# A change to a kernel

A Trainium2 kernel in raw Bass. Each change is traced through the code before it is run; then its result is given, and at the end why.

## The inputs

From the reference program:

~~~python
D_MODEL = 2048
BATCH = 1
SEQ = 256
DEPTH = 1
PLE_DIM = 256
GDN_HEADS = 8
GDN_DK = 128
GDN_DV = 128
GDN_CONV = 4
GDN_CHUNK = 64
MOBA_HEADS = 8
MOBA_DH = 128
MOBA_BLOCK = 256
MOBA_TOPK = 3
MOBA_Q_BLOCK = 64
D_FF = -(-8 * D_MODEL // (3 * 256)) * 256
RMS_EPS = 1e-6
GDN_QK_W = GDN_HEADS * GDN_DK
GDN_V_W = GDN_HEADS * GDN_DV
MOBA_W = MOBA_HEADS * MOBA_DH
MIX_W = GDN_V_W + MOBA_W
IN_SPLITS = (GDN_QK_W, GDN_QK_W, GDN_V_W, GDN_V_W, GDN_HEADS, GDN_HEADS, MOBA_W, MOBA_W, MOBA_W)
IN_W = sum(IN_SPLITS)
CONV_W = 2 * GDN_QK_W + GDN_V_W
kernel_name = "hybrid_gdn_moba_parallel_heads"
_drawn_inputs = setup_inputs
def setup_inputs(seed: int = 0) -> dict:
    key = jax.random.key(seed)
    ks = jax.random.split(key, 20)
    f32 = jnp.float32
    nrm = lambda k, shape, s: jax.random.normal(k, shape, f32) * s
    gain = lambda k, shape: 1.0 + 0.02 * jax.random.normal(k, shape, f32)
    dt = jnp.exp(jax.random.uniform(ks[6], (DEPTH, GDN_HEADS), f32, np.log(1e-3), np.log(1e-1)))
    return {
        "x": jax.random.normal(ks[0], (BATCH, SEQ, D_MODEL), f32),
        "p": jax.random.normal(ks[1], (DEPTH, BATCH, SEQ, PLE_DIM), f32),
        "attn_norm": gain(ks[2], (DEPTH, D_MODEL)),
        "w_in": nrm(ks[3], (DEPTH, D_MODEL, IN_W), D_MODEL ** -0.5),
        "conv_w": nrm(ks[4], (DEPTH, CONV_W, GDN_CONV), GDN_CONV ** -0.5),
        "A_log": jnp.log(jax.random.uniform(ks[5], (DEPTH, GDN_HEADS), f32, 1.0, 16.0)),
        "dt_bias": dt + jnp.log(-jnp.expm1(-dt)),
        "gdn_norm": gain(ks[7], (DEPTH, GDN_DV)),
        "q_norm": gain(ks[8], (DEPTH, MOBA_DH)),
        "k_norm": gain(ks[9], (DEPTH, MOBA_DH)),
        "w_o": nrm(ks[10], (DEPTH, MIX_W, D_MODEL), MIX_W ** -0.5),
        "ffn_norm": gain(ks[11], (DEPTH, D_MODEL)),
        "w_gate": nrm(ks[12], (DEPTH, D_MODEL, D_FF), D_MODEL ** -0.5),
        "w_up": nrm(ks[13], (DEPTH, D_MODEL, D_FF), D_MODEL ** -0.5),
        "w_down": nrm(ks[14], (DEPTH, D_FF, D_MODEL), D_FF ** -0.5),
        "ple_norm": gain(ks[15], (DEPTH, D_MODEL)),
        "w_ple_gate": nrm(ks[16], (DEPTH, D_MODEL, D_MODEL), D_MODEL ** -0.5),
        "w_ple_proj": nrm(ks[17], (DEPTH, PLE_DIM, D_MODEL), PLE_DIM ** -0.5),
    }
def setup_inputs(seed=0):
    import zlib
    import numpy as np
    out = dict(_drawn_inputs(seed))
    spreads = {}
    factors = {'attn_norm': 4.014,
     'gdn_norm': 7.059,
     'q_norm': 8.0,
     'k_norm': 8.0,
     'ffn_norm': 12.793,
     'ple_norm': 200.0,
     'p': 8.0,
     'w_ple_gate': 8.0,
     'w_ple_proj': 8.0}
    for name, (base, spread) in spreads.items():
        noise = np.random.default_rng([zlib.crc32(name.encode()), seed]).standard_normal(out[name].shape)
        drawn = base * np.exp(spread * noise) if base else spread * noise
        out[name] = __import__('jax').numpy.asarray(drawn.astype(out[name].dtype))
    for name, factor in factors.items():
        out[name] = (out[name] * factor).astype(out[name].dtype)
    return out
~~~

## The kernel

This version passes the check below. Parts that the changes do not touch are left out, as marked.

~~~python
from contextlib import ExitStack
import concourse.bass as bass
from concourse import mybir
ALU = mybir.AluOpType
ACT = mybir.ActivationFunctionType
AX_X = mybir.AxisListType.X
F32 = mybir.dt.float32
F32R = mybir.dt.float32r
P = 128
TOK = 256
NT = TOK // P
D = 2048
KT = D // P
CB = 512
FF = 5632
HEADS = 8
HG = 4
PLE = 256
CONV = 4
EPS = 1e-6
BANKS = 4
RING = 4
KU = 2
LEAD = 3
CHAN = 3 * HEADS
C_Z, C_BA, C_MOBA = 3 * HEADS * P, 4 * HEADS * P, 4 * HEADS * P + 2 * HEADS
LEVELS = 7
NEG = -1e30
UPB = KT // KU
U_QKV, B_QKV = 0, 0
U_Z, B_Z = U_QKV + 6 * UPB, 6
U_MIX, B_MIX = U_Z + 2 * UPB, 8
U_WO, B_WO = U_MIX + 6 * UPB, 14
FF_A, FF_B = 6, 5
U_GUA, B_GUA = U_WO + 4 * UPB, 18
U_DA, B_DA = U_GUA + FF_A * 2 * UPB, B_GUA + 2 * FF_A
U_GUB, B_GUB = U_DA + 4 * (FF_A * 4 // KU), B_DA + 4
U_DB, B_DB = U_GUB + FF_B * 2 * UPB, B_GUB + 2 * FF_B
U_PP, B_PP = U_DB + 4 * (FF_B * 4 // KU), B_DB + 4
U_PG, B_PG = U_PP + 4, B_PP + 4
UNITS = U_PG + 4 * UPB
assert not any(u % RING for u in (U_QKV, U_Z, U_MIX, U_WO, U_GUA, U_DA, U_GUB, U_DB, U_PP, U_PG))
QKV_BLOCKS = [(kind, half) for half in range(2) for kind in range(3)]
H2 = P // 2
SPLIT_STEPS = {f"{n}{l}" for n in "YZ" for l in range(1, LEVELS - 1)} | {f"TT{LEVELS - 2}"}
TWO_BANKS = SPLIT_STEPS | {"ct"}
LATER = {"c1": "ct", "c0": "ct", "cs": "ct", "cm": "ct", "o_s": "o", "o_n": "o", "m_sq": "mT", "m_n": "mT", "sx": "sc", "sn": "sc"}
def chunk_steps(b):
    steps = ["q_tok", "k_tok", "gcrow", "v_tok", "rest", "gramQ", "gramA", "rest"]
    for l in range(1, LEVELS - 1):
        steps += [f"Y{l}", f"Z{l}"]
    steps += [f"TT{LEVELS - 2}", f"Y{LEVELS - 1}", "ZT"]
    if b % 2:
        steps += ["ks", "u", "qs", "o", "rest", "o_s", "rest", "o_n", "rest", "ogT"]
    else:
        steps += ["u", "S", "o", "rest", "o_s", "rest", "rest", "o_n", "rest", "ogT"]
    return [(s, b) for s in steps]
# ... lines 58 to 115 left out
                last_read[i] = position[{"ct": ("cs", b), "baT": ("ct", 1)}.get(s, (s, b))]
    banks.update({(s, b): banks[LATER[s], b] for s, b in order if s in LATER})
    return first, at, banks
LAST_PIECES = ((0, 0, CB), (1, 0, CB // 2), (1, CB // 2, CB))
def build(nc, A):
    FIRST, AT, BANK_OF = plan()
    with ExitStack() as ctx:
        place = [16512]
        def sb(name, shape, dtype=F32, at=None):
            size = 4
            for n in shape[1:]:
                size *= n
            where = place[0] if at is None else at
            if at is None:
                place[0] += (size + 31) // 32 * 32
            return nc.alloc_sbuf_tensor_at(name, shape, dtype, offset=where)
        def sem(name):
            return ctx.enter_context(nc.semaphore(name))
        def bank(name):
            return ctx.enter_context(nc.psum_tensor(name, [P, CB], F32))
        xT_hi = sb("xT_hi", [P, KT, TOK], F32R)
        xT_lo = sb("xT_lo", [P, KT, TOK], F32R)
        raw = [sb(f"raw{i}", [P, KU, CB]) for i in range(RING)]
        w_hi = [sb(f"w_hi{i}", [P, KU, CB], F32R) for i in range(RING)]
        w_lo = [sb(f"w_lo{i}", [P, KU, CB], F32R) for i in range(RING)]
        mix = place[0]
        KIB = 1024
# ... lines 143 to 149 left out
        G = [{n: sb(f"{n}{c}", [P, HG, P], at=mix + (40 + 12 * c + 2 * i) * KIB) for i, n in enumerate(names)}
# ... lines 151 to 166 left out
        row_a = sb("row_a", [KT, P], at=mix + 28 * KIB)
# ... lines 168 to 184 left out
        ident = sb("ident", [P, P])
        triu = sb("triu", [P, P])
        ones = sb("ones", [P, P])
# ... lines 188 to 192 left out
        NROW = 3 * KT + 3
        rows = sb("rows", [NROW - KT, P])
        gains = sb("gains", [P, NROW + 2])
        G_ATTN, G_FFN, G_PLE, G_GDN, G_Q, G_K = 0, KT, 2 * KT, 3 * KT, 3 * KT + 1, 3 * KT + 2
        G_QS, G_OG = NROW, NROW + 1
# ... lines 198 to 204 left out
        half = sb("half", [P, 2 * HEADS])
# ... lines 206 to 214 left out
        h_s, h_ms, h_rs = ([sb(f"{n}{i}", [P, NT]) for i in range(2)] for n in ("h_s", "h_ms", "h_rs"))
        pair = [[bank(f"pair{i}{t}") for t in range(2)] for i in range(2)]
        bg = [bank(f"bg{i}") for i in range(BANKS)]
        raw_landed = [sem(f"raw_landed{i}") for i in range(RING)]
        hi_ready, lo_ready, unit_used = sem("hi_ready"), sem("lo_ready"), sem("unit_used")
        pair_free = [sem("pair_free0"), sem("pair_free1")]
        bank_full = [sem(f"bank_full{i}") for i in range(BANKS)]
        bank_free = [sem(f"bank_free{i}") for i in range(BANKS)]
        x_landed, p_landed, attn_landed = [sem(f"x_landed{q}") for q in range(4)], sem("p_landed"), sem("attn_landed")
        small_landed, rows_landed, ba_landed = sem("small_landed"), sem("rows_landed"), sem("ba_landed")
        masks_ready, consts_ready, out_landed = sem("masks_ready"), sem("consts_ready"), sem("out_landed")
        x_sq, x_rstd, ba_scaled = [sem("x_sq0"), sem("x_sq1")], sem("x_rstd"), sem("ba_scaled")
        taps_landed = sem("taps_landed")
        k0_hi, k0_lo = sem("k0_hi"), sem("k0_lo")
        gain_s, x_hi, p_hi, ba_hi, ba_lo = sem("gain_s"), sem("x_hi"), sem("p_hi"), sem("ba_hi"), sem("ba_lo")
        tap3, taps, conv_done = sem("tap3"), sem("taps"), sem("conv_done")
        beta_ready, dt_dve, dt_act, g_ready, egc_ready = (
            sem(n) for n in ("beta_ready", "dt_dve", "dt_act", "g_ready", "egc_ready"))
# ... lines 233 to 247 left out
        def where(step):
            i, use = BANK_OF[step]
            return bg[i], i, use
        def wait_full(eng, step):
            _, i, use = where(step)
            eng.wait_ge(bank_full[i], use + 1)
        def wait_read(eng, step):
            _, i, use = where(step)
            eng.wait_ge(bank_free[i], use + 1)
        def read_out(step, instruction):
            instruction.then_inc(bank_free[where(step)[1]], 1)
        def halves(ap):
            return ap[:, 0:HG * H2].rearrange("p (h n) -> p h n", h=HG)
        def over_heads_half(ap):
            return ap.unsqueeze(1).to_broadcast([P, HG, H2])
        def wait_full_both(eng, step, b):
            wait_full(eng, (step, b))
            wait_full(eng, (step + "+", b))
        def heads(ap):
            return ap.rearrange("p (h n) -> p h n", h=HG)
        def over_cols(ap):
            return ap.unsqueeze(2).to_broadcast([P, HG, P])
        def over_heads(ap):
            return ap.unsqueeze(1).to_broadcast([P, HG, P])
        def wait_block(eng, last_unit):
            eng.wait_ge(unit_used, last_unit + 1)
        def wait_pair_read(eng, block):
            eng.wait_ge(pair_free[block % 2], 2 * (block // 2 + 1))
# ... lines 276 to 282 left out
        x_d = A["x"][0].rearrange("(t p) n -> p t n", p=P)
# ... lines 284 to 286 left out
        def _(sp):
            def load(u, j, w, k, col):
                if not isinstance(u, int) or u >= RING:
                    sp.wait_ge(lo_ready, u - (RING - 1))
                sp.dma_start(raw[j % RING][:], w[:, k:k + KU, bass.ds(col, CB)]).then_inc(raw_landed[j % RING], 16)
            def load_x(q):
                cs = slice(q * CB, (q + 1) * CB)
                sp.dma_start(h[:, :, cs], x_d[:, :, cs]).then_inc(x_landed[q], 16)
            sp.dma_start(row_a[:], A["attn_norm"][0].rearrange("(k p) -> k p", p=P)).then_inc(attn_landed, 16)
            load_x(0)
            for j in range(6 * UPB):
                kind, half = QKV_BLOCKS[j // UPB]
                load(U_QKV + j, j, w_in, KU * (j % UPB), kind * HEADS * P + half * CB)
                if j in (1, 2, 3):
                    load_x(j)
                if j == 3:
                    sp.dma_start(tap_rows[:], A["conv_w"][0].rearrange("(m p) j -> m (p j)", p=P)).then_inc(taps_landed, 16)
                    sp.dma_start(rows[0:KT, :], A["ffn_norm"][0].rearrange("(k p) -> k p", p=P)).then_inc(rows_landed, 16)
                    sp.dma_start(rows[KT:2 * KT, :], A["ple_norm"][0].rearrange("(k p) -> k p", p=P)).then_inc(rows_landed, 16)
                    for i, n in enumerate(("gdn_norm", "q_norm", "k_norm")):
                        sp.dma_start(rows[2 * KT + i:2 * KT + i + 1, :], A[n]).then_inc(rows_landed, 16)
                if j == 4:
                    sp.dma_start(wba_raw[:], w_in[:, :, C_BA:C_MOBA]).then_inc(ba_landed, 16)
                if j == 6:
                    sp.dma_start(a_log[:], A["A_log"].to_broadcast([P, HEADS])).then_inc(small_landed, 16)
                    sp.dma_start(dt_b[:], A["dt_bias"].to_broadcast([P, HEADS])).then_inc(small_landed, 16)
                if j == 8:
                    sp.dma_start(p_in[:], A["p"][0, 0].rearrange("(t p) n -> p t n", p=P)).then_inc(p_landed, 16)
            for j in range(2 * UPB):
                load(U_Z + j, j, w_in, KU * (j % UPB), C_Z + j // UPB * CB)
            with sp.Fori(0, 3) as i:
                for j in range(2 * UPB):
                    load(i * (2 * UPB) + (U_MIX + j), j, w_in, KU * (j % UPB), i * (2 * CB) + (C_MOBA + j // UPB * CB))
            for b in range(4):
                for j in range(UPB):
                    load(U_WO + b * UPB + j, j, w_o, KU * j, b * CB)
            for u0, u1, n, at in ((U_GUA, U_DA, FF_A, 0), (U_GUB, U_DB, FF_B, FF_A)):
                with sp.Fori(0, n) as i:
                    for j in range(2 * UPB):
                        w = w_gate if j < UPB else w_up
                        load(i * (2 * UPB) + (u0 + j), j, w, KU * (j % UPB), i * CB + at * CB)
                per = n * 4 // KU
                with sp.Fori(0, 2) as i:
                    for j in range(2 * per):
                        load(i * (2 * per) + (u1 + j), j, w_down, at * 4 + KU * (j % per),
                             i * (2 * CB) + j // per * CB)
            for b in range(4):
                load(U_PP + b, b, w_pp, 0, b * CB)
            with sp.Fori(0, 2) as i:
                for j in range(2 * UPB):
                    load(i * (2 * UPB) + (U_PG + j), j, w_pg, KU * (j % UPB), i * (2 * CB) + j // UPB * CB)
            for b in range(3):
                sp.wait_ge(out_ready, NT * (b + 1))
                sp.dma_start(out_d[:, :, b * CB:(b + 1) * CB], h[:, :, b * CB:(b + 1) * CB]).then_inc(out_landed, 16)
            for n, (t, lo, up) in enumerate(LAST_PIECES):
                sp.wait_ge(out_ready, NT * 3 + n + 1)
                sp.dma_start(out_d[:, t, 3 * CB + lo:3 * CB + up], h[:, t, 3 * CB + lo:3 * CB + up]).then_inc(out_landed, 16)
            sp.wait_ge(out_landed, 16 * (3 + len(LAST_PIECES)))
        @block.gpsimd
        def _(pool):
            g = nc.gpsimd
            n = 0
            def mask(ins):
                nonlocal n
                n += 1
                ins.then_inc(masks_ready, 1)
                pool.wait_ge(masks_ready, n)
            mask(g.memset(half[:], -0.5))
            mask(g.memset(root[:], 0.5))
            mask(g.memset(ones[:], 1.0))
            mask(g.memset(ident[:], 0.0))
            g.affine_select(out=ident[:], in_=ident[:], compare_op=ALU.not_equal, fill=1.0, base=0,
                            pattern=[[-1, P]], channel_multiplier=1).then_inc(consts_ready, 1)
            def rstd(out, mid, ss, scale, eps, done, count):
                g.tensor_scalar(mid, ss, scale, eps, ALU.mult, ALU.add).then_inc(done, 1)
                pool.wait_ge(done, 2 * count + 1)
                g.tensor_tensor(out, mid, half[:, 0:mid.shape[1]], ALU.pow).then_inc(done, 1)
            mask(g.affine_select(out=triu[:], in_=ones[:], compare_op=ALU.is_ge, fill=0.0, base=0,
                                 pattern=[[1, P]], channel_multiplier=-1))
# ... lines 366 to 389 left out
            def post(step, b):
                c, hg = b % 2, b // 2
                B = G[c]
                hs = slice(HG * hg, HG * hg + HG)
                if step == "k_tok":
                    pool.wait_ge(k_mean, b + 1)
                    g.tensor_tensor(k_len[c][:], k_ms[c][:], root[:, 0:HG], ALU.pow).then_inc(len_ready, 1)
                    pool.wait_ge(fac_ready, 2 * (b + 1))
                    pool.wait_ge(q_sum, b + 1)
                    g.tensor_tensor(B["T"][:], over_heads(triu[:]), over_cols(k_fac[c][:]),
                                    ALU.mult).then_inc(ftri_ready, 1)
                elif step == "gcrow":
                    pool.wait_ge(exp_ready, b + 1)
                    pool.wait_ge(ftri_ready, b + 1)
                    g.tensor_tensor(B["Y"][:], B["Y"][:], B["T"][:], ALU.mult).then_inc(decay_ready, 1)
                    if not c:
                        wait_read(pool, ("k_tok", b))
                        pool.wait_ge(decay_ready, b + 1)
                        g.tensor_tensor(B["KD"][:], B["KD"][:], B["Y"][:, :, P - 1:P].to_broadcast([P, HG, P]),
                                        ALU.mult).then_inc(kd_ready, 1)
                elif step == "m_sq":
                    pool.wait_ge(m_mean, b + 1)
                    g.tensor_tensor(m_rs[c][:], m_ms[c][:], half[:, 0:HG], ALU.pow).then_inc(m_rstd, 1)
                elif step == "o_s":
                    pool.wait_ge(o_sum, 2 * (b + 1))
                    g.tensor_tensor(o_rs[c][:], o_ms[c][:], half[:, 0:HG], ALU.pow).then_inc(o_rstd, 1)
# ... lines 416 to 431 left out
        def _(pe):
            mm, tp = nc.tensor.matmul, nc.tensor.transpose
            def use(u):
                pe.wait_ge(lo_ready, u + 1)
            def k_tile(j, kk, hi, lo, banks, first, last):
                wh, wl = w_hi[j % RING][:, kk, :], w_lo[j % RING][:, kk, :]
                for t in range(NT):
                    ts = slice(t * P, t * P + P)
                    mm(banks[t][:], hi[:, ts], wh, start=first, stop=False)
                    mm(banks[t][:], hi[:, ts], wl, start=False, stop=False)
                    m = mm(banks[t][:], lo[:, ts], wh, start=False, stop=last)
                return m
            def k_tile_ba(k, bk):
                o = bk[0:2 * HEADS, 0:TOK]
                mm(o, wba_hi[:, k, :], xT_hi[:, k, :], start=(k == 0), stop=False)
                mm(o, wba_lo[:, k, :], xT_hi[:, k, :], start=False, stop=False)
                return mm(o, wba_hi[:, k, :], xT_lo[:, k, :], start=False, stop=(k == KT - 1))
            def burst(s):
# ... lines 450 to 477 left out
                if step == "gains":
                    pe.wait_ge(rows_landed if b else attn_landed, 16 * 5 if b else 16)
                    if b:
                        last = tp(bk[:, 0:NROW - KT], rows[:], ident[0:NROW - KT, 0:NROW - KT])
                    else:
                        pe.wait_ge(consts_ready, 1)
                        last = tp(bk[:, 0:KT], row_a[:], ident[0:KT, 0:KT])
                elif step in ("x", "hA", "hB"):
                    if step == "x":
                        pe.wait_ge(x_landed[b // 2], 16)
                    elif b % 2 == 0:
                        block = (B_WO if step == "hA" else B_DB) + b // 2
                        wait_pair_read(pe, block)
                    for kk in range(2):
                        for t in range(NT):
                            k = 2 * b + kk
                            last = tp(bk[:, kk * TOK + t * P:kk * TOK + t * P + P], h[:, t, k * P:(k + 1) * P], ident[:])
                elif step == "p":
                    pe.wait_ge(p_landed, 16)
                    for kk in range(2):
                        for t in range(NT):
# ... lines 499 to 554 left out
            def delta(step, b, bh, B, c, hg):
# ... lines 556 to 616 left out
                return last
            def warm_up(count):
                for _ in range(count):
                    mm(pair[1][1][:, 0:P], ones[:], ones[:], start=True, stop=True)
            pe.wait_ge(masks_ready, 3)
            warm_up(5)
            burst(("gains", 0))
            warm_up(3)
            burst(("x", 0))
            burst(("x", 1))
            warm_up(6)
            for n in range(6):
                if n >= 2:
                    wait_pair_read(pe, B_QKV + n - 2)
# ... lines 631 to 633 left out
                    pe.wait_ge(bank_free[i], use_n)
                for j in range(UPB):
                    u = U_QKV + n * UPB + j
                    if u:
                        use(u)
                    for kk in range(KU):
                        k = KU * j + kk
                        if n == 0 and kk == 0:
                            wait_read(pe, ("x", j))
                        if u == 0:
                            pe.wait_ge(lo_ready if kk else k0_lo, 1)
                        last = k_tile(j, kk, xT_hi[:, k, :], xT_lo[:, k, :], pair[n % 2], k == 0, k == KT - 1)
                        if kk == KU - 1:
                            last.then_inc(unit_used, 1)
# ... lines 648 to 672 left out
            def mixed(b, k):
                if b == 0 and k in (0, HG):
                    for c in range(2):
                        wait_read(pe, ("ogT", k // HG * 2 + c))
                if b == 0 and k >= HEADS:
                    wait_read(pe, ("pv", k - HEADS))
                if k < HEADS:
                    return og_hi[:, k, :], og_lo[:, k, :]
                return om_hi[:, k - HEADS, :], om_lo[:, k - HEADS, :]
            straight(U_WO, B_WO, 4, UPB, mixed)
            def turn_act():
                for q in range(2):
                    for kk in range(2):
                        for t in range(NT):
                            cs = slice((2 * q + kk) * P, (2 * q + kk + 1) * P)
                            m = tp(bg[q][:, kk * TOK + t * P:kk * TOK + t * P + P], act_s[t][:, cs], ident[:])
                    m.then_inc(ff_full[q], 1)
# ... lines 690 to 713 left out
                def turn_last():
                    pe.wait_ge(pair_free[1], bd)
                    turn_act()
                def activations(b, k):
                    if b == 0 and k in (0, 4 * (n - 1)):
                        for q in range(2):
                            pe.wait_ge(ff_free[q], n0 + (n if k else n - 1))
                    return actT_hi[:, k, :], actT_lo[:, k, :]
                straight(ud, bd, 4, n * 4 // KU, activations, turn_last)
            def normed(b, k):
                if b == 0 and k in (0, 12):
                    for g in (range(6) if k == 0 else (6, 7)):
                        wait_read(pe, ("hB", g))
                return xT_hi[:, k, :], xT_lo[:, k, :]
# ... lines 728 to 750 left out
        @block.scalar
        def _(act):
            f = nc.scalar.activation
            act.wait_ge(masks_ready, 1)
            f(warm[:], half[:, 0:1], ACT.Square)
            def split(u, j):
                act.wait_ge(raw_landed[j % RING], (u - j % RING) * (16 // RING) + 16)
                if not isinstance(u, int) or u >= RING:
                    act.wait_ge(unit_used, u - (RING - 1))
                f(w_hi[j % RING][:], raw[j % RING][:], ACT.Copy).then_inc(hi_ready, 1)
            def post(step, b):
                bk, i, use_n = where((step, b))
                bh = heads(bk[:])
                c, hg = b % 2, b // 2
                ts = slice(c * P, c * P + P)
                B = G[c]
# ... lines 767 to 772 left out
                elif step == "gains":
                    wait_full(act, s)
                    f(gains[:, KT:NROW], bk[:, 0:NROW - KT], ACT.Copy).then_inc(gain_s, 1)
                    f(gains[:, G_OG:G_OG + 1], bk[:, G_GDN - KT:G_GDN - KT + 1], ACT.Copy,
                      scale=float(P) ** 0.5).then_inc(gain_s, 1)
# ... lines 778 to 780 left out
                elif step in ("x", "hA", "hB"):
                    col = {"x": G_ATTN, "hA": G_FFN, "hB": G_PLE}[step]
                    wait_full(act, s)
                    for kk in range(2):
                        k = 2 * b + kk
                        f(xT_hi[:, k, :], bk[:, kk * TOK:(kk + 1) * TOK], ACT.Copy,
                          scale=gains[:, col + k:col + k + 1]).then_inc(x_hi, 1)
                elif step == "p":
                    wait_full(act, s)
                    f(pT_hi[:].rearrange("p k n -> p (k n)"), bk[:], ACT.Copy).then_inc(p_hi, 1)
                elif step == "taps":
                    wait_full(act, s)
# ... lines 793 to 807 left out
                    wait_full(act, s)
                    f(sc["egc"][:], bk[:, 0:2 * HEADS].rearrange("p (t n) -> p t n", t=NT), ACT.Exp).then_inc(egc_ready, 1)
                elif step == "ct":
                    kind, half = QKV_BLOCKS[b]
                    if b:
                        act.wait_ge(conv_done, 2 * b)
                    else:
                        wait_read(act, ("taps", 0))
                    for m in range(4):
                        t0 = kind * HEADS + 4 * half + m
                        key = ("ct+" if m > 1 else "ct", b)
                        if m % 2 == 0:
                            wait_full(act, key)
                        cs = slice(m % 2 * TOK, (m % 2 + 1) * TOK)
                        f(mn[m // 2][:, cs], where(key)[0][:, cs], ACT.Copy,
                          scale=convw[:, t0 * CONV + CONV - 1:t0 * CONV + CONV]).then_inc(tap3, 1)
                elif step == "cs":
                    for q in range(2):
# ... lines 826 to 886 left out
                elif step == "pv":
                    wait_full(act, s)
                    f(om_hi[:, b, :], bk[:, 0:TOK], ACT.Copy).then_inc(om_hi_ready, 1)
            def pp_end(b):
                wait_block(act, U_PP + b)
                for t in range(NT):
                    f(pp[:, t, b * CB:(b + 1) * CB], pair[(B_PP + b) % 2][t][:], ACT.Copy).then_inc(pair_free[(B_PP + b) % 2], 1)
            def x_square(q):
                act.wait_ge(x_landed[2 * q], 16)
                act.wait_ge(x_landed[2 * q + 1], 16)
                cs = slice(q * (D // 2), (q + 1) * (D // 2))
                f(x_junk[:, cs], h[:, 0, cs], ACT.Square, scale=float(D) ** -0.5,
                  accum_out=x_half[0][:, q:q + 1]).then_inc(x_sq[0], 1)
            post("gains", 0)
            post("x", 0)
            post("x", 1)
            act.wait_ge(raw_landed[0], 16)
            f(w_hi[0][:, 0, :], raw[0][:, 0, :], ACT.Copy).then_inc(k0_hi, 1)
            f(w_hi[0][:, 1, :], raw[0][:, 1, :], ACT.Copy).then_inc(hi_ready, 1)
            split(1, 1)
            def qkv_end(n):
                wait_block(act, U_QKV + n * UPB + UPB - 1)
                if n == 0:
                    act.wait_ge(x_rstd, 4)
                for t in range(NT):
                    f(tq[t][:], pair[n % 2][t][:], ACT.Copy, scale=x_rs[:, t:t + 1]).then_inc(pair_free[n % 2], 1)
            def z_end(b):
                wait_block(act, U_Z + (b + 1) * UPB - 1)
                if b:
                    wait_pair_read(act, B_Z + b - 1)
                else:
                    act.wait_ge(conv_done, 12)
                for t in range(NT):
                    f(sq[t][:], pair[(B_Z + b) % 2][t][:], ACT.Sigmoid, scale=x_rs[:, t:t + 1]).then_inc(z_sig, 1)
            for n in range(6):
                for j in range(UPB):
# ... lines 923 to 927 left out
                    for k in range(2):
                        for s in AT[u][k]:
                            post(*s)
                    if n == 0 and j == UPB - 1:
                        act.wait_ge(ba_landed, 16)
                        f(wba_hi[:], wba_raw[:], ACT.Copy).then_inc(ba_hi, 1)
                    if n == 2 and j in (1, 5):
                        post("ba" if j == 1 else "gc", 0)
# ... lines 936 to 938 left out
            def mix_end(b):
                wait_block(act, U_MIX + b * UPB + UPB - 1)
                n = B_MIX + b
                for t in range(NT):
                    f(mv[:, t, (b - 4) * CB:(b - 3) * CB], pair[n % 2][t][:], ACT.Copy,
                      scale=x_rs[:, t:t + 1]).then_inc(pair_free[n % 2], 1)
            def res_end(last_unit, i, n):
                wait_block(act, last_unit)
                bno = (B_WO if i == 0 else B_DB) + n
                wait_pair_read(act, bno)
                for t in range(NT):
                    f(junk[:], h[:, t, n * CB:(n + 1) * CB], ACT.Square, accum_out=h_ss[i][:, t, n:n + 1]).then_inc(h_sq, 1)
                    act.wait_ge(h_sq, 8 * i + 2 * n + t + 1)
# ... lines 952 to 962 left out
            def turned(n, kt):
                for q in range(2):
                    act.wait_ge(ff_full[q], n + 1)
                    act.wait_ge(h_rstd, 2)
                    f(actT_hi[:, bass.ds(kt + 2 * q, 2), :], bg[q][:].rearrange("p (k n) -> p k n", k=2),
                      ACT.Copy).then_inc(act_hi_ready, 1)
# ... lines 969 to 1028 left out
        def _(dve):
            v = nc.vector
            def split(u, j):
                dve.wait_ge(hi_ready, u + 1)
                v.tensor_tensor(w_lo[j % RING][:], raw[j % RING][:], w_hi[j % RING][:].bitcast(F32),
                                ALU.subtract).then_inc(lo_ready, 1)
            hi_base = {"x": 0, "hA": KT, "hB": 2 * KT}
            def flip(out, tile):
                return v.transpose(out[:].rearrange("p h n -> p (h n)"), tile[:].rearrange("p h n -> p (h n)"))
            def post(step, b):
                bk, i, use_n = where((step, b))
                bh = heads(bk[:])
                c, hg = b % 2, b // 2
                ts = slice(c * P, c * P + P)
                B = G[c]
                hs = slice(HG * hg, HG * hg + HG)
                s = (step, b)
                if step in ("x", "hA", "hB"):
                    col = {"x": G_ATTN, "hA": G_FFN, "hB": G_PLE}[step]
                    dve.wait_ge(x_hi, hi_base[step] + 2 * b + 2)
                    for kk in range(2):
                        k = 2 * b + kk
                        m = v.scalar_tensor_tensor(out=xT_lo[:, k, :], in0=bk[:, kk * TOK:(kk + 1) * TOK],
                                                   scalar=gains[:, col + k:col + k + 1],
                                                   in1=xT_hi[:, k, :].bitcast(F32), op0=ALU.mult, op1=ALU.subtract)
                    read_out(s, m)
                elif step == "p":
                    dve.wait_ge(p_hi, 1)
                    read_out(s, v.tensor_tensor(pT_lo[:].rearrange("p k n -> p (k n)"), bk[:],
# ... lines 1058 to 1082 left out
                    read_out(s, v.tensor_copy(sc["gc"][:], bk[:, 0:2 * HEADS].rearrange("p (t n) -> p t n", t=NT)))
                elif step in ("ct", "c1", "c0"):
                    tap = {"ct": 2, "c1": 1, "c0": 0}[step]
                    kind, half = QKV_BLOCKS[b]
                    sh = CONV - 1 - tap
                    for m in range(4):
                        t0 = kind * HEADS + 4 * half + m
                        if tap == 2:
                            dve.wait_ge(tap3, b * 4 + (m // 2 * 2 + 2))
                        else:
# ... lines 1093 to 1095 left out
                        v.scalar_tensor_tensor(out=o, in0=src, scalar=convw[:, t0 * CONV + tap:t0 * CONV + tap + 1], in1=o,
                                               op0=ALU.mult, op1=ALU.add).then_inc(taps, 1)
                elif step == "cm":
                    kind, half = QKV_BLOCKS[b]
                    for q in range(2):
                        wait_read(dve, ("ct+" if q else "ct", b))
                        t0 = kind * HEADS + 4 * half + 2 * q
                        v.tensor_tensor(ch[:, t0:t0 + 2, :], mn[q][:].rearrange("p (m n) -> p m n", m=2),
                                        sq[q][:].rearrange("p (m n) -> p m n", m=2), ALU.mult).then_inc(conv_done, 1)
                elif step == "q_tok":
# ... lines 1106 to 1225 left out
                elif step == "sn":
# ... lines 1227 to 1230 left out
                    v.tensor_scalar(o[:, 0:P], o[:, 0:P], inv[:, 0:1], None, ALU.mult)
                    v.tensor_scalar(o[:, P:3 * P], o[:, P:3 * P], inv[:, 1:2], None, ALU.mult).then_inc(p_ready, 1)
                elif step == "pv":
                    dve.wait_ge(om_hi_ready, b + 1)
                    read_out(s, v.tensor_tensor(om_lo[:, b, :], bk[:, 0:TOK], om_hi[:, b, :].bitcast(F32), ALU.subtract))
            post("x", 0)
            post("x", 1)
            def x_square(q):
                dve.wait_ge(x_landed[2 * q], 16)
                dve.wait_ge(x_landed[2 * q + 1], 16)
                cs = slice(q * (D // 2), (q + 1) * (D // 2))
                v.tensor_tensor_reduce(x_junk2[:, cs], h[:, 1, cs], h[:, 1, cs], 1.0 / D, 0.0, ALU.mult, ALU.add,
                                       x_half[1][:, q:q + 1]).then_inc(x_sq[1], 1)
            dve.wait_ge(k0_hi, 1)
            v.tensor_tensor(w_lo[0][:, 0, :], raw[0][:, 0, :], w_hi[0][:, 0, :].bitcast(F32), ALU.subtract).then_inc(k0_lo, 1)
            dve.wait_ge(hi_ready, 1)
            v.tensor_tensor(w_lo[0][:, 1, :], raw[0][:, 1, :], w_hi[0][:, 1, :].bitcast(F32), ALU.subtract).then_inc(lo_ready, 1)
            split(1, 1)
            def z_end(b):
                for t in range(NT):
                    dve.wait_ge(z_sig, 2 * b + t + 1)
                    v.scalar_tensor_tensor(out=zg[:, t, b * CB:(b + 1) * CB], in0=pair[(B_Z + b) % 2][t][:],
                                           scalar=x_rs[:, t:t + 1], in1=sq[t][:], op0=ALU.mult,
                                           op1=ALU.mult).then_inc(pair_free[(B_Z + b) % 2], 1)
            for n in range(6):
                for j in range(UPB):
# ... lines 1257 to 1261 left out
                    for k in range(2):
                        for s in AT[u][k]:
                            post(*s)
                    if n == 0 and j == UPB - 1:
                        dve.wait_ge(ba_hi, 1)
                        v.tensor_tensor(wba_lo[:], wba_raw[:], wba_hi[:].bitcast(F32), ALU.subtract).then_inc(ba_lo, 1)
                    if n == 2 and j in (1, 5):
                        post("ba" if j == 1 else "gc", 0)
            def res_end(last_unit, i, n):
                wait_block(dve, last_unit)
                bno = (B_WO if i == 0 else B_DB) + n
                for t in range(NT):
                    o = h[:, t, n * CB:(n + 1) * CB]
                    v.tensor_tensor(o, o, pair[bno % 2][t][:], ALU.add).then_inc(pair_free[bno % 2], 1)
                if n == 3:
                    dve.wait_ge(h_sq, 8 * (i + 1))
                    v.reduce_sum(h_s[i][:], h_ss[i][:], AX_X).then_inc(h_sum, 1)
# ... lines 1279 to 1287 left out
            def turned(n, kt):
                for q in range(2):
                    dve.wait_ge(act_hi_ready, n * 2 + (q + 1))
                    ks = bass.ds(kt + 2 * q, 2)
                    v.tensor_tensor(actT_lo[:, ks, :], bg[q][:].rearrange("p (k n) -> p k n", k=2),
                                    actT_hi[:, ks, :].bitcast(F32), ALU.subtract).then_inc(ff_free[q], 1)
# ... lines 1294 to 1356 left out
_INS = ["x", "p", "attn_norm", "w_in", "conv_w", "A_log", "dt_bias", "gdn_norm", "q_norm", "k_norm",
        "w_o", "ffn_norm", "w_gate", "w_up", "w_down", "ple_norm", "w_ple_gate", "w_ple_proj"]
def kernel(**inputs):
# ... lines 1360 to 1365 left out
    for name in _INS:
        a = _np.ascontiguousarray(inputs[name])
        arrays[f"in_{name}_dram"] = a
        args[name] = nc.dram_tensor(f"in_{name}_dram", a.shape, _mybir.dt.from_np(a.dtype), kind="ExternalInput").ap()
    args["out"] = nc.dram_tensor("out_0_dram", (1, TOK, D), _mybir.dt.float32, kind="ExternalOutput").ap()
# ... lines 1371 to 1374 left out
~~~

## The check

Each version is built for the chip and then run in the instruction-level simulator with its race detector on. The run must end, and the outputs must be finite and agree with the reference within bounds. A version can fail by a data race, a semaphore race, a deadlock, NaN or inf, wrong values, a read of memory that it has not written, or a refusal by the build. The simulator fills memory that was never written with NaN and refuses most reads of bytes that still belong to an earlier tile.

## Change 1, to the kernel above

~~~diff
--- before.py
+++ after.py
@@ -116,6 +116,8 @@
                 last_read[i] = position[{"ct": ("cs", b), "baT": ("ct", 1)}.get(s, (s, b))]
     banks.update({(s, b): banks[LATER[s], b] for s, b in order if s in LATER})
     return first, at, banks
+X_PIECES = ((0, CB // 2), (CB // 2, CB), (CB, 2 * CB), (2 * CB, 3 * CB), (3 * CB, D))
+X_PIECE_OF = (0, 1, 2, 2, 3, 3, 4, 4)
 LAST_PIECES = ((0, 0, CB), (1, 0, CB // 2), (1, CB // 2, CB))
 def build(nc, A):
     FIRST, AT, BANK_OF = plan()
@@ -220,12 +222,13 @@
         pair_free = [sem("pair_free0"), sem("pair_free1")]
         bank_full = [sem(f"bank_full{i}") for i in range(BANKS)]
         bank_free = [sem(f"bank_free{i}") for i in range(BANKS)]
-        x_landed, p_landed, attn_landed = [sem(f"x_landed{q}") for q in range(4)], sem("p_landed"), sem("attn_landed")
+        x_landed, p_landed, attn_landed = [sem(f"x_landed{n}") for n in range(len(X_PIECES))], sem("p_landed"), sem("attn_landed")
         small_landed, rows_landed, ba_landed = sem("small_landed"), sem("rows_landed"), sem("ba_landed")
         masks_ready, consts_ready, out_landed = sem("masks_ready"), sem("consts_ready"), sem("out_landed")
         x_sq, x_rstd, ba_scaled = [sem("x_sq0"), sem("x_sq1")], sem("x_rstd"), sem("ba_scaled")
         taps_landed = sem("taps_landed")
         k0_hi, k0_lo = sem("k0_hi"), sem("k0_lo")
+        x_lo0 = sem("x_lo0")
         gain_s, x_hi, p_hi, ba_hi, ba_lo = sem("gain_s"), sem("x_hi"), sem("p_hi"), sem("ba_hi"), sem("ba_lo")
         tap3, taps, conv_done = sem("tap3"), sem("taps"), sem("conv_done")
         beta_ready, dt_dve, dt_act, g_ready, egc_ready = (
@@ -289,16 +292,15 @@
                 if not isinstance(u, int) or u >= RING:
                     sp.wait_ge(lo_ready, u - (RING - 1))
                 sp.dma_start(raw[j % RING][:], w[:, k:k + KU, bass.ds(col, CB)]).then_inc(raw_landed[j % RING], 16)
-            def load_x(q):
-                cs = slice(q * CB, (q + 1) * CB)
-                sp.dma_start(h[:, :, cs], x_d[:, :, cs]).then_inc(x_landed[q], 16)
-            sp.dma_start(row_a[:], A["attn_norm"][0].rearrange("(k p) -> k p", p=P)).then_inc(attn_landed, 16)
+            def load_x(n):
+                cs = slice(*X_PIECES[n])
+                sp.dma_start(h[:, :, cs], x_d[:, :, cs]).then_inc(x_landed[n], 16)
             load_x(0)
             for j in range(6 * UPB):
                 kind, half = QKV_BLOCKS[j // UPB]
                 load(U_QKV + j, j, w_in, KU * (j % UPB), kind * HEADS * P + half * CB)
-                if j in (1, 2, 3):
-                    load_x(j)
+                if j < 4:
+                    load_x(j + 1)
                 if j == 3:
                     sp.dma_start(tap_rows[:], A["conv_w"][0].rearrange("(m p) j -> m (p j)", p=P)).then_inc(taps_landed, 16)
                     sp.dma_start(rows[0:KT, :], A["ffn_norm"][0].rearrange("(k p) -> k p", p=P)).then_inc(rows_landed, 16)
@@ -351,9 +353,9 @@
                 n += 1
                 ins.then_inc(masks_ready, 1)
                 pool.wait_ge(masks_ready, n)
+            mask(g.memset(ones[:], 1.0))
             mask(g.memset(half[:], -0.5))
             mask(g.memset(root[:], 0.5))
-            mask(g.memset(ones[:], 1.0))
             mask(g.memset(ident[:], 0.0))
             g.affine_select(out=ident[:], in_=ident[:], compare_op=ALU.not_equal, fill=1.0, base=0,
                             pattern=[[-1, P]], channel_multiplier=1).then_inc(consts_ready, 1)
@@ -484,7 +486,7 @@
                         last = tp(bk[:, 0:KT], row_a[:], ident[0:KT, 0:KT])
                 elif step in ("x", "hA", "hB"):
                     if step == "x":
-                        pe.wait_ge(x_landed[b // 2], 16)
+                        pe.wait_ge(x_landed[X_PIECE_OF[b]], 16)
                     elif b % 2 == 0:
                         block = (B_WO if step == "hA" else B_DB) + b // 2
                         wait_pair_read(pe, block)
@@ -618,13 +620,13 @@
             def warm_up(count):
                 for _ in range(count):
                     mm(pair[1][1][:, 0:P], ones[:], ones[:], start=True, stop=True)
-            pe.wait_ge(masks_ready, 3)
+            pe.wait_ge(masks_ready, 1)
             warm_up(5)
             burst(("gains", 0))
             warm_up(3)
             burst(("x", 0))
+            warm_up(3)
             burst(("x", 1))
-            warm_up(6)
             for n in range(6):
                 if n >= 2:
                     wait_pair_read(pe, B_QKV + n - 2)
@@ -634,14 +636,16 @@
                     pe.wait_ge(bank_free[i], use_n)
                 for j in range(UPB):
                     u = U_QKV + n * UPB + j
-                    if u:
+                    if u > 1:
                         use(u)
                     for kk in range(KU):
                         k = KU * j + kk
-                        if n == 0 and kk == 0:
+                        if k == 0:
+                            pe.wait_ge(x_lo0, 1)
+                        elif n == 0 and kk == (not j):
                             wait_read(pe, ("x", j))
-                        if u == 0:
-                            pe.wait_ge(lo_ready if kk else k0_lo, 1)
+                        if u < 2:
+                            pe.wait_ge(lo_ready if kk else k0_lo, u + 1)
                         last = k_tile(j, kk, xT_hi[:, k, :], xT_lo[:, k, :], pair[n % 2], k == 0, k == KT - 1)
                         if kk == KU - 1:
                             last.then_inc(unit_used, 1)
@@ -751,14 +755,15 @@
         @block.scalar
         def _(act):
             f = nc.scalar.activation
-            act.wait_ge(masks_ready, 1)
+            act.dma_start(row_a[:], A["attn_norm"][0].rearrange("(k p) -> k p", p=P)).then_inc(attn_landed, 16)
+            act.wait_ge(masks_ready, 2)
             f(warm[:], half[:, 0:1], ACT.Square)
             def split(u, j):
                 act.wait_ge(raw_landed[j % RING], (u - j % RING) * (16 // RING) + 16)
                 if not isinstance(u, int) or u >= RING:
                     act.wait_ge(unit_used, u - (RING - 1))
                 f(w_hi[j % RING][:], raw[j % RING][:], ACT.Copy).then_inc(hi_ready, 1)
-            def post(step, b):
+            def post(step, b, half=None):
                 bk, i, use_n = where((step, b))
                 bh = heads(bk[:])
                 c, hg = b % 2, b // 2
@@ -781,7 +786,7 @@
                 elif step in ("x", "hA", "hB"):
                     col = {"x": G_ATTN, "hA": G_FFN, "hB": G_PLE}[step]
                     wait_full(act, s)
-                    for kk in range(2):
+                    for kk in (0, 1) if half is None else (half,):
                         k = 2 * b + kk
                         f(xT_hi[:, k, :], bk[:, kk * TOK:(kk + 1) * TOK], ACT.Copy,
                           scale=gains[:, col + k:col + k + 1]).then_inc(x_hi, 1)
@@ -808,13 +813,13 @@
                     wait_full(act, s)
                     f(sc["egc"][:], bk[:, 0:2 * HEADS].rearrange("p (t n) -> p t n", t=NT), ACT.Exp).then_inc(egc_ready, 1)
                 elif step == "ct":
-                    kind, half = QKV_BLOCKS[b]
+                    kind, part = QKV_BLOCKS[b]
                     if b:
                         act.wait_ge(conv_done, 2 * b)
                     else:
                         wait_read(act, ("taps", 0))
                     for m in range(4):
-                        t0 = kind * HEADS + 4 * half + m
+                        t0 = kind * HEADS + 4 * part + m
                         key = ("ct+" if m > 1 else "ct", b)
                         if m % 2 == 0:
                             wait_full(act, key)
@@ -892,18 +897,22 @@
                 for t in range(NT):
                     f(pp[:, t, b * CB:(b + 1) * CB], pair[(B_PP + b) % 2][t][:], ACT.Copy).then_inc(pair_free[(B_PP + b) % 2], 1)
             def x_square(q):
-                act.wait_ge(x_landed[2 * q], 16)
-                act.wait_ge(x_landed[2 * q + 1], 16)
+                for n in ((3, 4) if q else (0, 1, 2)):
+                    act.wait_ge(x_landed[n], 16)
                 cs = slice(q * (D // 2), (q + 1) * (D // 2))
                 f(x_junk[:, cs], h[:, 0, cs], ACT.Square, scale=float(D) ** -0.5,
                   accum_out=x_half[0][:, q:q + 1]).then_inc(x_sq[0], 1)
+            def split_k(u, k):
+                if not k:
+                    act.wait_ge(raw_landed[u], 16)
+                f(w_hi[u][:, k, :], raw[u][:, k, :], ACT.Copy).then_inc(hi_ready if k else k0_hi, 1)
             post("gains", 0)
-            post("x", 0)
+            for k in range(KU):
+                post("x", 0, k)
+                split_k(0, k)
             post("x", 1)
-            act.wait_ge(raw_landed[0], 16)
-            f(w_hi[0][:, 0, :], raw[0][:, 0, :], ACT.Copy).then_inc(k0_hi, 1)
-            f(w_hi[0][:, 1, :], raw[0][:, 1, :], ACT.Copy).then_inc(hi_ready, 1)
-            split(1, 1)
+            for k in range(KU):
+                split_k(1, k)
             def qkv_end(n):
                 wait_block(act, U_QKV + n * UPB + UPB - 1)
                 if n == 0:
@@ -928,7 +937,7 @@
                     for k in range(2):
                         for s in AT[u][k]:
                             post(*s)
-                    if n == 0 and j == UPB - 1:
+                    if n == 0 and j == 5:
                         act.wait_ge(ba_landed, 16)
                         f(wba_hi[:], wba_raw[:], ACT.Copy).then_inc(ba_hi, 1)
                     if n == 2 and j in (1, 5):
@@ -1035,7 +1044,7 @@
             hi_base = {"x": 0, "hA": KT, "hB": 2 * KT}
             def flip(out, tile):
                 return v.transpose(out[:].rearrange("p h n -> p (h n)"), tile[:].rearrange("p h n -> p (h n)"))
-            def post(step, b):
+            def post(step, b, half=None):
                 bk, i, use_n = where((step, b))
                 bh = heads(bk[:])
                 c, hg = b % 2, b // 2
@@ -1045,13 +1054,16 @@
                 s = (step, b)
                 if step in ("x", "hA", "hB"):
                     col = {"x": G_ATTN, "hA": G_FFN, "hB": G_PLE}[step]
-                    dve.wait_ge(x_hi, hi_base[step] + 2 * b + 2)
-                    for kk in range(2):
+                    for kk in (0, 1) if half is None else (half,):
                         k = 2 * b + kk
+                        dve.wait_ge(x_hi, hi_base[step] + k + 1)
                         m = v.scalar_tensor_tensor(out=xT_lo[:, k, :], in0=bk[:, kk * TOK:(kk + 1) * TOK],
                                                    scalar=gains[:, col + k:col + k + 1],
                                                    in1=xT_hi[:, k, :].bitcast(F32), op0=ALU.mult, op1=ALU.subtract)
-                    read_out(s, m)
+                    if half == 0:
+                        m.then_inc(x_lo0, 1)
+                    else:
+                        read_out(s, m)
                 elif step == "p":
                     dve.wait_ge(p_hi, 1)
                     read_out(s, v.tensor_tensor(pT_lo[:].rearrange("p k n -> p (k n)"), bk[:],
@@ -1083,10 +1095,10 @@
                     read_out(s, v.tensor_copy(sc["gc"][:], bk[:, 0:2 * HEADS].rearrange("p (t n) -> p t n", t=NT)))
                 elif step in ("ct", "c1", "c0"):
                     tap = {"ct": 2, "c1": 1, "c0": 0}[step]
-                    kind, half = QKV_BLOCKS[b]
+                    kind, part = QKV_BLOCKS[b]
                     sh = CONV - 1 - tap
                     for m in range(4):
-                        t0 = kind * HEADS + 4 * half + m
+                        t0 = kind * HEADS + 4 * part + m
                         if tap == 2:
                             dve.wait_ge(tap3, b * 4 + (m // 2 * 2 + 2))
                         else:
@@ -1096,10 +1108,10 @@
                         v.scalar_tensor_tensor(out=o, in0=src, scalar=convw[:, t0 * CONV + tap:t0 * CONV + tap + 1], in1=o,
                                                op0=ALU.mult, op1=ALU.add).then_inc(taps, 1)
                 elif step == "cm":
-                    kind, half = QKV_BLOCKS[b]
+                    kind, part = QKV_BLOCKS[b]
                     for q in range(2):
                         wait_read(dve, ("ct+" if q else "ct", b))
-                        t0 = kind * HEADS + 4 * half + 2 * q
+                        t0 = kind * HEADS + 4 * part + 2 * q
                         v.tensor_tensor(ch[:, t0:t0 + 2, :], mn[q][:].rearrange("p (m n) -> p m n", m=2),
                                         sq[q][:].rearrange("p (m n) -> p m n", m=2), ALU.mult).then_inc(conv_done, 1)
                 elif step == "q_tok":
@@ -1233,19 +1245,22 @@
                 elif step == "pv":
                     dve.wait_ge(om_hi_ready, b + 1)
                     read_out(s, v.tensor_tensor(om_lo[:, b, :], bk[:, 0:TOK], om_hi[:, b, :].bitcast(F32), ALU.subtract))
-            post("x", 0)
-            post("x", 1)
             def x_square(q):
-                dve.wait_ge(x_landed[2 * q], 16)
-                dve.wait_ge(x_landed[2 * q + 1], 16)
+                for n in ((3, 4) if q else (0, 1, 2)):
+                    dve.wait_ge(x_landed[n], 16)
                 cs = slice(q * (D // 2), (q + 1) * (D // 2))
                 v.tensor_tensor_reduce(x_junk2[:, cs], h[:, 1, cs], h[:, 1, cs], 1.0 / D, 0.0, ALU.mult, ALU.add,
                                        x_half[1][:, q:q + 1]).then_inc(x_sq[1], 1)
-            dve.wait_ge(k0_hi, 1)
-            v.tensor_tensor(w_lo[0][:, 0, :], raw[0][:, 0, :], w_hi[0][:, 0, :].bitcast(F32), ALU.subtract).then_inc(k0_lo, 1)
-            dve.wait_ge(hi_ready, 1)
-            v.tensor_tensor(w_lo[0][:, 1, :], raw[0][:, 1, :], w_hi[0][:, 1, :].bitcast(F32), ALU.subtract).then_inc(lo_ready, 1)
-            split(1, 1)
+            def split_k(u, k):
+                dve.wait_ge(hi_ready if k else k0_hi, u + 1)
+                v.tensor_tensor(w_lo[u][:, k, :], raw[u][:, k, :], w_hi[u][:, k, :].bitcast(F32),
+                                ALU.subtract).then_inc(lo_ready if k else k0_lo, 1)
+            for k in range(KU):
+                post("x", 0, k)
+                split_k(0, k)
+            post("x", 1)
+            for k in range(KU):
+                split_k(1, k)
             def z_end(b):
                 for t in range(NT):
                     dve.wait_ge(z_sig, 2 * b + t + 1)
@@ -1262,7 +1277,7 @@
                     for k in range(2):
                         for s in AT[u][k]:
                             post(*s)
-                    if n == 0 and j == UPB - 1:
+                    if n == 0 and j == 5:
                         dve.wait_ge(ba_hi, 1)
                         v.tensor_tensor(wba_lo[:], wba_raw[:], wba_hi[:].bitcast(F32), ALU.subtract).then_inc(ba_lo, 1)
                     if n == 2 and j in (1, 5):
~~~

### Trace

1. Hunks in order.
- `X_PIECES`, `X_PIECE_OF`: five column pieces of x, and a map from x step to piece.
- `x_landed`: now five semaphores. `x_lo0` is new.
- SP: `load_x(n)` loads a piece, with pieces 1..4 after units 0..3. The `row_a` load leaves SP.
- Pool: `ones` is set first, then `half`, `root`, `ident`.
- PE `burst`: x waits on the mapped piece. The warm-up waits for `masks_ready` 1, and three warm-ups sit between x0 and x1.
- PE unit loop: new waits `x_lo0`, `k0_lo`, `lo_ready` for units 0 and 1.
- ACT: issues the `row_a` DMA, waits `masks_ready` 2, takes x0 by halves, and splits units 0 and 1 by k (`split_k`). `wba_hi` moves to j == 5.
- DVE: x, hA and hB wait per k on `x_hi`. Units 0 and 1 are split by k, and `wba_lo` moves to j == 5.
- `half` becomes a parameter of ACT's and DVE's `post` functions, and `part` replaces the old local.

2. Do the pieces cover the reads? Step b reads k = 2b and 2b+1, columns 256b to 256b+256. b=0 is 0..256, piece 0. b=1 is 256..512, piece 1. b=2 and 3 lie in 512..1024, piece 2. b=4 and 5 lie in piece 3, and b=6 and 7 in piece 4. `x_square(0)` reads 0..1024 and waits for 0, 1, 2. `x_square(1)` waits for 3, 4. Each semaphore has one DMA and is awaited at 16. Covered.

3. Who issues piece 4? `if j < 4: load_x(j + 1)` gives 1, 2, 3, 4. All are issued before load 4, which waits `lo_ready` 1. Of SP's loads, nothing before `lo_ready` 1 needs more than piece 0 and raw[0], so there is no cycle here.

4. `row_a`: ACT is a legal HWDGE issuer, and the destination is SBUF. PE waits `attn_landed` 16 before the transpose. The increment of 16 is the full count that the Trainium skill's DMA page requires. Closed.

5. Masks. Counts are ones 1, half 2, root 3, ident 4. PE `warm_up` reads only `ones` after 1. ACT reads `half` after 2. The identity select still raises `consts_ready` after count 4, and gains waits for it. The total of four is unchanged for later masks.

6. Warm-ups between x0 and x1 write `pair[1][1]`. The x steps write bg banks. The first real use of pair[1] is n=1, on PE itself, with `start` at k == 0. No other engine reads pair[1] before that. Fine.

7. PE waits, first trips.
- u=0, kk=0: `x_lo0` 1, then `k0_lo` 1.
- u=0, kk=1: `kk == (not j)` is 1 == True, so `wait_read(("x", 0))`, then `lo_ready` 1.
- u=1, kk=0: `not j` is False, equal to 0, so it waits for x1, then `k0_lo` 2.
- u=1, kk=1: `lo_ready` 2.
- u=2: `use(2)` waits `lo_ready` 3.

The last trip of n=0, j=7, waits x7 at kk=0. For n>0, only k == 0 repeats `x_lo0`, already met.

Increments: `k0_hi` and `k0_lo` rise once in each of `split_k(0,0)` and `split_k(1,0)`. `hi_ready` and `lo_ready` rise in `(0,1)` and `(1,1)`, so the totals reach 2 as before and the later `u + 1` counts agree.

8. Does PE read `w_hi` and `xT_hi` only after ACT's writes? `w_lo` k=0 follows `k0_hi` at u+1, and `xT_lo` k follows `x_hi` at k+1. PE's waits on DVE results inherit both. `raw[0]` reuse waits `lo_ready` 1, raised by DVE's last read, which itself follows `hi_ready`. DVE is strict FIFO. Closed.

9. Deadlock at the start? ACT runs gains, x0 half 0, `split_k(0,0)`, x0 half 1, `split_k(0,1)`, x1, then unit 1. DVE runs the same order, each item waiting only on its ACT twin. ACT waits only on bank-full and landed DMAs. PE bursts gains, x0, x1 before any matmul. No cycle in the printed lines.

10. `wba` at j == 5: its DMA is issued after load 4, which needs only `lo_ready` 1. DVE waits `ba_hi`. Its aliasing lines are left out. No early read is printed.

11. The name `half`: the old `kind, half = ...` already made it local in ACT's and DVE's `post`, so the tensor could not be read there. The printed ct, c1, c0 and cm now use `part`. The omitted lines inside c1/c0 cannot be judged.

12. Is `x_hi` right at hA? base 16, b=0: waits 17 then 18; b=7: 31 and 32. hB starts at 33. ACT raises it once per k in order. The data of each half is therefore complete before DVE uses it as `in1`.

13. What did the old `2 * b + 2` wait also order? One x step uses one bank: `bk[:, kk * TOK:(kk + 1) * TOK]`, 256 fp32 per half, 512 in all, exactly 2 KiB. Formerly DVE touched the bank only after ACT's second read. Now `dve.wait_ge(x_hi, hi_base[step] + k + 1)` admits DVE's read of half 0 after ACT's first read, while ACT's read of half 1 is still to come.

Step x1, with numbers: ACT's kk=0 raises `x_hi` to 3, and ACT goes directly to kk=1 in the same bank. DVE needs 3 and reads columns 0..255 of all 128 partitions. Is there a wait from ACT on DVE between? `post("x", 1)` on ACT has only `wait_full`, `f`, `f`. None.

For x0, `split_k(0,0)` stands between, but it waits on `raw_landed[0]`, not on DVE's read. `x_lo0` is awaited only by PE. Also unordered.

14. Do two reads at disjoint columns matter? The Trainium skill's PSUM page says ScalarE read with VectorE read on one bank and quadrant raises `PSUM_COLLISION`, disjoint columns included, and that colliding readers mostly get wrong data. Both operands cover every quadrant, so it applies. The printed ct code keeps such an order: DVE waits `tap3` at `m // 2 * 2 + 2`, both ACT reads of the bank, although one column half would need only m+1. `z_end` hands over whole banks by t. The removed order was the one that kept ACT and DVE apart.

15. The same happens for all eight x steps, and for hA and hB. PE's write to a reused bank still follows `bank_free`, raised after DVE's last half; ACT's last read precedes that through `x_hi`. So only ACT against DVE is exposed.

16. Weighing. Counts, pieces and liveness close. The one surviving fault is ACT's read of half 1 and DVE's read of half 0 of one PSUM bank, with no wait ordering them, met at x0 or x1 at the start of the run. Whether the detector flags two reads is the residual doubt. The forecast is a PSUM bank conflict.

Verdict before the run: it fails with a data race (chance of passing: 30 in 100).

### Result

The version failed with a data race.

~~~text
PsumBankConflict: PSUM bank conflict (core 0): DVE READ(bg1) and the earlier Activation READ(bg1) both use PSUM bank 5, partitions 0-31, and nothing orders them: the earlier instruction is Activation instruction #6 and engine DVE is only synchronized with Activation instructions through #4.
Prior Instruction I-7272 : ACT Activation wait:S[bank_full1]>=1 out=[dt.float32r@xT_hi_49_set+256:[[4096, 128], [1, 256]]] in=[dt.float32@bg1_set+256:[[512, 128], [1, 256]], 0, dt.float32@gains_130_set+1:[[53, 128], [1, 1]], 0] func=ActivationFunctionType.Copy  update:S[x_hi]++1
Current Instruction I-8950 : DVE TensorScalarPtr wait:S[x_hi]>=1 out=[dt.float32r@xT_lo_50_set:[[4096, 128], [1, 256]]] in=[dt.float32@bg1_set:[[512, 128], [1, 256]], dt.float32@gains_130_set:[[53, 128], [1, 1]], dt.float32@xT_hi_49_set:[[4096, 128], [1, 256]]] op0=AluOpType.mult reverse0=False op1=AluOpType.subtract reverse1=False apply_transpose=False is_tensor_scalar_addr=False is_scalar_tensor_tensor=True is_tensor_tensor_scan=False negate_second_output=False  update:S[x_lo0]++1
~~~

## Trying a fix

Step 13 found it: I-7272 is ACT's half 1 of x0 on `bg1`, I-8950 DVE's half 0, admitted by `x_hi` 1. ACT must await `x_lo0` before half 1, keeping the halves staggered; unsplit x, hA and hB need DVE to await both `x_hi` increments.

~~~diff
--- before.py
+++ after.py
@@ -787,4 +787,6 @@
                     col = {"x": G_ATTN, "hA": G_FFN, "hB": G_PLE}[step]
                     wait_full(act, s)
+                    if half == 1:
+                        act.wait_ge(x_lo0, 1)
                     for kk in (0, 1) if half is None else (half,):
                         k = 2 * b + kk
@@ -1057,5 +1059,5 @@
                     for kk in (0, 1) if half is None else (half,):
                         k = 2 * b + kk
-                        dve.wait_ge(x_hi, hi_base[step] + k + 1)
+                        dve.wait_ge(x_hi, hi_base[step] + (2 * b + 2 if half is None else k + 1))
                         m = v.scalar_tensor_tensor(out=xT_lo[:, k, :], in0=bk[:, kk * TOK:(kk + 1) * TOK],
                                                    scalar=gains[:, col + k:col + k + 1],
~~~

On x0 the bank now passes from ACT to DVE, back through `x_lo0`, and again through `x_hi` 2. DVE's half 0 needs only `x_hi` 1, so there is no cycle. Every unsplit step reads on DVE after both ACT reads. The new wait adds no increment. The remaining risk is a second fault, likely in left-out aliases around the moved `wba_hi` split, which the early stop could have hidden. Chance of passing: 88 in 100.

The patched version passed the check.

The pass bears out the staggered order on x0 and the paired wait elsewhere; the patched version was not run on a chip, and neither hunk was tested alone. The patch cures the fault, giving up the per-half handover in unsplit steps. "ACT must await `x_lo0`" is too strong: DVE could instead await `x_hi` 2 before half 0. Likewise the unsplit steps do not strictly "need" the paired wait: ACT could take turns there too, with a semaphore that DVE raises after its first half. The forecast's left-out aliases were a guess; no such fault showed.

## Why change 1 failed

The deciding rule, on the Trainium skill's PSUM page, forbids ScalarE and VectorE to use one bank and quadrant together, reads at disjoint columns included. Before the change, DVE's wait for `2 * b + 2` put both ACT reads first. On a chip, colliding readers raise `PSUM_COLLISION` and mostly get wrong data; in x0 the `w_hi` copy stands between ACT's reads, so overlap depends on timing, while unsplit steps issue them back to back.

The trace in hindsight. Steps 13 and 14 decided it, and both hold. Recounting agrees: x1 kk=0 raises `x_hi` to 3, and the waits at hA ran from 17 to 32.

Step 9's "before any matmul" is false as written: the `warm_up` matmuls run before `gains` and between the bursts, and ACT also waits for `masks_ready` 2. Neither closes a cycle, since the warm-ups add no wait after `masks_ready` 1 and Pool's first two memsets wait for nobody else. Step 9 also rests partly on left-out lines: the ACT branch for `("gains", 0)` is not printed. Step 10's aliasing and part of step 11's c1/c0 body are left out too.

The result settles step 16's "residual doubt": the checker does flag two reads. It names only x0. The exposure that step 15 finds in the other x steps, hA and hB follows from the code and no run showed it; the patched version closes it with the `2 * b + 2` wait.

To carry over. When a wait between two of TensorE, ScalarE and VectorE is refined from whole-bank to per-half, check whether the earlier engine still has an access to that PSUM bank and quadrant outstanding; disjoint columns and read-only use do not excuse it, while a wait that makes the halves take turns does.
